# A change to a kernel

A Trainium2 kernel in raw Bass. Each change is traced through the code before it is run; then its result is given, and at the end why.

## The inputs

From the reference program:

~~~python
D_MODEL = 1024
BATCH = 1
SEQ = 512
DEPTH = 2
HEAD_DIM = 64
BLOCK = 128
DIFF_HEADS = 6
DIFF_QK_DIM = HEAD_DIM // 2
DIFF_V_DIM = HEAD_DIM
DIFF_WIDTH = DIFF_HEADS * DIFF_V_DIM
GMLP_GROUPS = 4
GMLP_GROUP_DIM = 64
GMLP_WIDTH = GMLP_GROUPS * GMLP_GROUP_DIM
CHUNK = 128
SWA_HEADS = 6
SWA_KV_HEADS = 2
SWA_GROUP = SWA_HEADS // SWA_KV_HEADS
SWA_WIDTH = SWA_HEADS * HEAD_DIM
WINDOW = 128
MIX_WIDTH = DIFF_WIDTH + GMLP_WIDTH + SWA_WIDTH
IN_SIZES = (DIFF_HEADS * 2 * DIFF_QK_DIM, DIFF_HEADS * 2 * DIFF_QK_DIM, DIFF_WIDTH,
            GMLP_WIDTH, GMLP_WIDTH,
            SWA_WIDTH, SWA_KV_HEADS * HEAD_DIM, SWA_KV_HEADS * HEAD_DIM)
IN_WIDTH = 384 + 384 + 384 + 256 + 256 + 384 + 128 + 128
D_FF = ((-(-8 * D_MODEL // 3) + 255) // 256) * 256
PLE_DIM = 256
N_ATTN_HEADS = DIFF_HEADS + SWA_HEADS
ALIBI_MAX_EXP = 8.0
EPS = 1e-6
NEG_INF = -1e30
RET_HEADS = 4
RET_DK = 128
RET_DV = 128
RET_CHUNK = 128
RET_THETA = 10000.0
DIL_HEADS = 8
DIL_DH = 64
def setup_inputs(seed=0):
    out = dict(first_inputs(seed))
    for name, value in second_inputs(seed + 1).items():
        if name != "x":
            out[name + "_2"] = value
    return out
def setup_inputs(seed=0):
    import zlib
    import numpy as np
    out = dict(_drawn_inputs(seed))
    spreads = {}
    factors = {'lam_q2': 6.723,
     'gmlp_ln_b': 4.587,
     'swa_sinks': 5.18,
     'g_ple_gate': 3.877,
     'ffn_pre_norm_2': 4.539,
     'gla_b_a_2': 5.654,
     'ffn_post_norm_2': 4.741}
    for name, (base, spread) in spreads.items():
        noise = np.random.default_rng([zlib.crc32(name.encode()), seed]).standard_normal(out[name].shape)
        drawn = base * np.exp(spread * noise) if base else spread * noise
        out[name] = __import__('jax').numpy.asarray(drawn.astype(out[name].dtype))
    for name, factor in factors.items():
        out[name] = (out[name] * factor).astype(out[name].dtype)
    return out
~~~

## The kernel

This version passes the check below. Parts that the changes do not touch are left out, as marked.

~~~python
import math
from contextlib import ExitStack
import numpy as np
import concourse.bass as bass
from concourse import mybir
F32 = mybir.dt.float32
F32R = mybir.dt.float32r
I32 = mybir.dt.int32
ACT = mybir.ActivationFunctionType
ALU = mybir.AluOpType
AX = mybir.AxisListType
P = 128
D = 1024
S = 512
# ... lines 15 to 22 left out
PLAIN, PAIRS_ST = 10, 17
BLOCK = UNIT // 2
A11, A12, S1, S3, S2, S4, A22 = range(7)
B11, T1, T2, B21, B22, T3, T4 = range(7)
# ... lines 27 to 89 left out
def program(nc, x_in, p_in, weights, cols_in, gmlp_in, dist_in, ident_in, rotary_in,
# ... lines 91 to 93 left out
    with ExitStack() as ctx:
# ... lines 95 to 110 left out
        w_lo, w_sum = sb_shared("w_lo", [P, RING, UNIT], F32, F32R)
# ... lines 112 to 151 left out
        bank = ctx.enter_context(nc.psum_tensor("bank", [P, 8, 512], F32))
# ... lines 153 to 207 left out
        st_sum, st_hi, st_lo = sem("st_sum"), sem("st_hi"), sem("st_lo")
# ... lines 209 to 264 left out
        FIRST = [sum(a + b for a, b in WORK[:n]) for n in range(len(WORK) + 1)]
        UNIT_SLOT, UNIT_EARLY = {}, {}
        for s in range(9, 18):
            last = 8 * (s - 8) - 1
            UNIT_SLOT[s] = max(n for n in range(SLOTS) if FIRST[n] <= last and sum(WORK[n]))
# ... lines 270 to 308 left out
        PT_ACT = [sum(pt_by_act(q) for q in range(p + 1)) for p in range(PAIRS)]
# ... lines 310 to 330 left out
        B_FIRST = [sum(a + b for a, b in B_WORK[:n]) for n in range(len(B_WORK) + 1)]
# ... lines 332 to 419 left out
        class Pairs:
            def __init__(self, name):
# ... lines 422 to 431 left out
                wide = lambda t: t.rearrange("p a (b c) -> p (a b) c", c=S // 2)
                late = [wide(mvl[:, m + j:m + j + 2, :]) for j in (0, 2)]
                self.both = {B21: mvh[:, m:m + 4, :]}
                split = lambda j: mvh[:, m:m + 4, :].rearrange("p k (j c) -> p j k c", j=2)[:, j]
                def homes(y, big, scr):
                    ys = [wide(y[:, 2 * j:2 * j + 2, :]) for j in range(1, 4)]
                    tail = [wide(big[:, FT + 2 * j:FT + 2 * j + 2, :]) for j in range(3)]
                    return {B11: ys[0], T3: ys[1], T1: ys[2], B21: tail[0], B22: tail[1], T2: tail[2],
                            T4: wide(scr[:, 6:8, :])}
                self.full, self.low = homes(y, big, scr), homes(y_r, big_r, scr_r)
# ... lines 442 to 444 left out
                self.high = {B11: wide(scr_r[:, 8:10, :]), T1: tabs[0], T2: tabs[1]}
                self.high.update({B21: split(0), B22: late[0], T3: self.low[B21], T4: self.low[B22]})
                self.low.update({B21: split(1), B22: late[1]})
# ... lines 448 to 455 left out
            def sum(self, form, n=1):
                return self.block(w_sum, form, n)
            def raw(self, p, row, half):
                return w_raw[:, (self.slot0 + 2 * (p % 2) + row) % RING, half * BLOCK:(half + 1) * BLOCK]
            def chain_bank(self, p):
                return banks[4 if p % 2 else 6]
            def side_bank(self, p):
                return banks[7 if not self.wide(p) else 1 if p % 2 else 3]
            def wide(self, p):
                return 0 < p < PAIRS_ST - 1
            def left_bank(self, p):
                return banks[0 if p % 2 else 2]
            def right(self, p):
                return self.side_bank(p)[:, 0:S // 2] if self.wide(p) else self.side_bank(p)[:, S // 2:S]
# ... lines 470 to 753 left out
        def _(act):
# ... lines 755 to 873 left out
            def ffn_in(name):
# ... lines 875 to 879 left out
                def form_high(form):
                    order = (B11, T1, T2, T3, B22, B21, T4)
# ... lines 882 to 885 left out
                def high(form, src, more=1):
                    nc.scalar.activation(st.hi(form), src, ACT.Copy).then_inc(st_hi, more)
                def raw_high(t, p, form, row, half, more=1):
                    act.wait_ge(st_loaded[p % 2][row], t * 16 + st.loads0[p % 2] + 16 * (p // 2 + 1))
                    high(form, st.raw(p, row, half), more)
                def sum_high(t, q, form, more=1):
                    act.wait_ge(st_sum, t * 8 + st.sum0 + 4 * q + (S1, S2, S4, S3).index(form) + 1)
                    high(form, st.sum(form), more)
# ... lines 894 to 911 left out
                def period(t, p):
# ... lines 913 to 922 left out
                    if p == 1:
                        silu_pair(t, 0)
                        sum_high(t, 1, S4)
# ... lines 926 to 950 left out
                    if q < PAIRS_ST:
                        sum_high(t, q, S2)
                        product_done(t, p, 5)
                        raw_high(t, q, A12, 0, 1)
# ... lines 955 to 957 left out
                    if p:
                        silu_pair(t, p)
                        if q < PAIRS_ST:
                            sum_high(t, q, S4)
# ... lines 962 to 965 left out
                def first_high(form, n, more=1):
                    act.wait_ge(st_sum, st.sum0 + n)
                    high(form, st.sum(form), more)
                for s in range(PLAIN - RING):
# ... lines 970 to 974 left out
                    if s == 5:
                        form_high(T1)
                        form_high(T2)
# ... lines 978 to 984 left out
                first_high(S2, 3, 2)
                raw_high(0, 0, A12, 0, 1)
                first_high(S4, 4)
                act.wait_ge(unit_done, L.u0 + PLAIN)
                form_high(B21)
# ... lines 990 to 1311 left out
        def _(dve):
# ... lines 1313 to 1382 left out
            def enter_halves(name, gain, norm, update, beside):
                L = lin[name]
                low_weights(L.u0 + 1)
                def low(k, half):
                    at = part(half)
                    dve.wait_ge(mv_hi, L.m0 + KT * half + k + 1)
                    nc.vector.scalar_tensor_tensor(out=mvl[:, k, at], in0=x[:, k, at], scalar=col(gain, k),
                                                   in1=mvh[:, k, at].bitcast(F32), op0=ALU.mult,
                                                   op1=ALU.subtract).then_inc(mv_lo, 1)
                for half in range(2):
                    spread_ready(norm, half)
                    for k in range(KT + 1):
# ... lines 1395 to 1398 left out
                        if k:
                            low(k - 1, half)
# ... lines 1401 to 1418 left out
            def enter_mixed(l):
                L, gain, mixed = lin[f"b_post_in{l}"], f"b_post{l}", add_mix(l)
                def low(k):
                    dve.wait_ge(mv_hi, L.m0 + k + 1)
                    nc.vector.scalar_tensor_tensor(out=mvl[:, k, :], in0=x[:, k, :], scalar=col(gain, k),
                                                   in1=mvh[:, k, :].bitcast(F32), op0=ALU.mult,
                                                   op1=ALU.subtract).then_inc(mv_lo, 1)
                for k in range(KT - 1):
                    mixed(k)
                low(0)
                low(1)
                mixed(KT - 1)
                for k in range(2, KT):
                    low(k)
            def ffn_in(name):
# ... lines 1434 to 1447 left out
                        out=out, in0=x[:, k, :].rearrange("p (a c) -> p a c", c=S // 2),
                        scalar=col(name[:-1].replace("a_ffn_in", "a_pre_ffn").replace("_in", "") + name[-1], k),
                        in1=banks[BCAST][:, :].rearrange("p (a c) -> p a c", c=S // 2), op0=ALU.mult, op1=ALU.mult)
                    if k == 3:
                        last.then_inc(form_sum, 1)
                    if k == KT - 1:
                        last.then_inc(dve_chain, 1)
                        chain.n += 1
                def form_low(form):
                    order = (B11, T1, T2, B21, B22, T3, T4)
                    dve.wait_ge(form_hi, st.form0 + order.index(form) + 1)
                    nc.vector.tensor_tensor(st.low[form], st.full[form], st.high[form].bitcast(F32),
                                            ALU.subtract).then_inc(form_lo, 1)
                def low(form, src, more, n=1):
                    nc.vector.tensor_tensor(st.lo(form, n), src, st.hi(form, n).bitcast(F32),
                                            ALU.subtract).then_inc(st_lo, more)
                def high_ready(t, q, n):
                    dve.wait_ge(st_hi, t * 14 + st.hi0 + 7 * q + n)
                def summed(t, q, form, a, b):
                    nc.vector.tensor_tensor(st.sum(form), a, b, ALU.add).then_inc(st_sum, 1)
                def sum_ready(t, q, n):
                    dve.wait_ge(st_sum, t * 8 + st.sum0 + 4 * q + n)
                def product_done(t, p, n):
                    dve.wait_ge(st_prod, t * 14 + st.prod0 + 7 * p + n)
                def first_sum(t, q):
                    dve.wait_ge(st_loaded[q % 2][1], t * 16 + st.loads0[q % 2] + 16 * (q // 2 + 1))
                    summed(t, q, S1, st.raw(q, 1, 0), st.raw(q, 1, 1))
                def second_sum(t, q):
                    sum_ready(t, q, 1)
                    summed(t, q, S2, st.sum(S1), st.raw(q, 0, 0))
                def fourth_sum(t, q):
                    sum_ready(t, q, 2)
                    summed(t, q, S4, st.sum(S2), st.raw(q, 0, 1))
                def third_sum(t, q):
                    summed(t, q, S3, st.raw(q, 0, 0), st.raw(q, 1, 0))
                def hidden(t, p):
                    product_done(t, p + 1, 3)
                    dve.wait_ge(silu_done, t * 2 + st.f0 + p + 1)
                    dve.wait_ge(st_u, t * 2 + st.u_0 + p + 1)
                    dst = big[:, bass.ds(t * 2 + PLAIN // 2 + p, 1), :].rearrange("p a b -> p (a b)")
                    nc.vector.scalar_tensor_tensor(out=dst, in0=st.chain_bank(p)[:, :], scalar=-1.0,
                                                   in1=g1[:, p % 2, :], op0=ALU.mult,
                                                   op1=ALU.mult).then_inc(hidden_ready, 1)
                def down_low(i):
                    dve.wait_ge(mv_hi, lin[name.replace("in", "out")].m0 + i + 1)
                    at = hidden_slot(name) + i
                    nc.vector.tensor_tensor(mvl[:, at, :], big[:, i, :], mvh[:, at, :].bitcast(F32),
                                            ALU.subtract).then_inc(mv_lo, 1)
                def last_half(t, p):
                    product_done(t, p, 7)
                    chained = st.chain_bank(p)
                    nc.vector.tensor_tensor(chained[:, S // 2:S], chained[:, 0:S // 2], fifth[:, p % 2, :],
                                            ALU.add).then_inc(st_u, 1)
                def period(t, p):
                    q = p + 1
                    more = q < PAIRS_ST
                    if p == 1:
                        high_ready(t, q, 1)
                        low(S3, st.sum(S3), 1)
                    if more:
                        high_ready(t, q, 2)
                        low(A11, st.raw(q, 0, 0), 1)
                        product_done(t, p, 2)
                        first_sum(t, q)
                    else:
                        down_low(0)
                        down_low(1)
                    if p:
                        hidden(t, p - 1)
                        high_ready(t, q, 3 if p == 1 else 4)
                        low(A22, st.raw(p, 1, 1), 1 if more else 2)
                    if more:
                        product_done(t, p, 4)
                        second_sum(t, q)
                        sum_ready(t, q, 2)
                        if p > 1:
                            low(S1, st.sum(S1, 2), 2, 2)
                        elif p:
                            high_ready(t, q, 4)
                            low(S1, st.sum(S1), 1)
# ... lines 1528 to 1543 stand in the diff
                        halves = lambda a: a.rearrange("p (j c) -> p j c", j=2)
                        g, b = halves(g1[:, p % 2, :]), halves(parted[:, (p + 1) % 2, :])
                        nc.vector.tensor_tensor(g, st.sides(p, 0), b, ALU.add).then_inc(gate_begun, 1)
                        fourth_sum(t, q)
                        dve.wait_ge(gate_begun, t * 2 + (PAIRS_ST - 2) * st.i + p)
                        gate = g1[:, p % 2, 0:S // 2]
                        nc.vector.tensor_tensor(gate, st.left_bank(p)[:, S // 2:S], gate, ALU.add).then_inc(bank_free, 1)
                    else:
                        nc.vector.tensor_tensor(g1[:, p % 2, :], st.side_bank(p)[:, :], parted[:, (p + 1) % 2, :],
                                                ALU.add).then_inc(bank_free, 1)
                        if more:
# ... lines 1555 to 1564 stand in the diff
                    for k in range(KT):
                        normal(k)
                        if k == 1:
                            unit(4)
                    full = st.full
                    dve.wait_ge(dve_chain, chain.n)
                    nc.vector.tensor_tensor(full[T1], full[B11], full[T3], ALU.subtract).then_inc(form_sum, 1)
                    unit(5)
                    dve.wait_ge(form_sum, st.form0 + 2)
                    nc.vector.scalar_tensor_tensor(out=full[T2], in0=full[T1], scalar=-1.0, in1=full[B22], op0=ALU.mult,
                                                   op1=ALU.subtract).then_inc(form_sum, 1)
                    nc.vector.tensor_tensor(full[T3], full[B22], full[T3], ALU.subtract).then_inc(form_sum, 3)
                    dve.wait_ge(form_sum, st.form0 + 3)
                    nc.vector.scalar_tensor_tensor(out=full[T4], in0=full[T2], scalar=-1.0, in1=full[B21], op0=ALU.mult,
                                                   op1=ALU.subtract).then_inc(form_sum, 1)
                    unit(6)
                    form_low(B11)
                    form_low(T1)
                    unit(7)
                    high_ready(0, 0, 2)
                    low(A11, st.raw(0, 0, 0), 2)
                    first_sum(0, 0)
                    third_sum(0, 0)
                    form_low(T2)
                    dve.wait_ge(unit_done, L.u0 + PLAIN - 1)
                    second_sum(0, 0)
                    dve.wait_ge(st_sum, st.sum0 + 3)
                    summed(0, 0, S4, st.sum(S2), st.raw(0, 0, 1))
                    high_ready(0, 0, 4)
                    low(S1, st.sum(S1, 2), 2, 2)
                    unit(8)
                    high_ready(0, 0, 7)
                    low(A12, st.raw(0, 0, 1), 1)
                    high_ready(0, 0, 8)
                    low(S2, st.sum(S2, 2), 2, 2)
                    unit(9)
                    for form in (B21, B22, T3, T4):
                        form_low(form)
                    period(0, 0)
                    period(0, 1)
                    pair_loop(dve, 2, PAIRS_ST - 2, period)
                    period(0, PAIRS_ST - 2)
                    period(0, PAIRS_ST - 1)
                    hidden(0, PAIRS_ST - 1)
                tail()
            def ffn_out(name):
                L, slot0 = lin[name], hidden_slot(name)
                def body(t, s):
                    dve.wait_ge(mv_hi, t * RING + L.m0 + s + 1)
                    src = big[:, bass.ds(t * RING + s, 1), :].rearrange("p a b -> p (a b)")
                    nc.vector.tensor_tensor(mvl[:, slot0 + s % 4, :], src, mvh[:, slot0 + s % 4, :].bitcast(F32),
                                            ALU.subtract).then_inc(mv_lo, 1)
                if name[0] == "a":
                    dve.wait_ge(p_hi, int(name[-1]) + 1)
                    nc.vector.tensor_tensor(mvl[:, 4:6, :], y[:, 0:2, :], mvh[:, 4:6, :].bitcast(F32),
                                            ALU.subtract).then_inc(p_lo, 1)
                for f in range(4, 6):
                    body(0, f)
                with dve.Fori(0, (FT - 6) // RING) as t:
                    for j in range(RING):
                        body(t, 6 + j)
            def window_low(l, b):
                dve.wait_ge(mv_hi, moved(l, f"w{b}") + 1)
                nc.vector.tensor_tensor(window_cat(mvl, b), banks[OUT][:, 0:3 * P].rearrange("p (a b) -> p a b", b=P),
                                        window_cat(mvh, b).bitcast(F32), ALU.subtract).then_inc(mv_lo, 1)
            def mixer_unit(s):
                L, m = lin["b_mix_in0"], B_TILES[s]
                src, i = banks[LIN[s % 4 if s < B_DENSE else s % 2]], s - 4
                dve.wait_ge(unit_done, L.u0 + s + 1)
                if not 0 <= i < 16:
                    nc.vector.tensor_tensor(big[:, m, :], src[:, :], rstd_b[:, :], ALU.mult).then_inc(bank_free, 1)
                    return
                cos, sin, step = (2, 3, 32) if i < 8 else (0, 1, 64)
                dve.wait_ge(tables_scaled, 2 if i < 8 else 4)
                ge(dve, rotated, i - 1)
                for p0 in range(0, P, 2 * step):
                    for a, b in ((p0, p0 + step), (p0 + step, p0)):
                        nc.vector.tensor_tensor(swapped[b:b + step, i % 2, :], src[a:a + step, :],
                                                y[a:a + step, sin, :], ALU.mult)
                nc.vector.tensor_tensor(big[:, m, :], src[:, :], y[:, cos, :], ALU.mult).then_inc(bank_free, 1)
# ... lines 1645 to 2120 left out
        def _(pe):
# ... lines 2122 to 2138 left out
            def wide(name):
                L = lin[name]
                mixed = name.startswith("b_mix_out")
                def body(t, s):
                    slot = (L.u0 + s) % RING
                    pe.wait_ge(w_lo_ready, t * RING + L.u0 + s + 1)
                    bank = mix_bank(int(name[-1]), s) if mixed else banks[LIN[s % 4]]
                    if not mixed:
                        pe.wait_ge(bank_free, t * RING + L.e0 + s - 3)
                    for k in range(8):
                        last = three(bank, slot, k, k, k == 0, k == 7)
                    last.then_inc(unit_done, 1)
                return L, body
# ... lines 2152 to 2188 left out
            def halves(norm, product):
                for half in range(2):
                    for i in range(SPLIT_FROM, KT):
                        for k in range(KT):
                            last = product(i, k, half)
# ... lines 2194 to 2200 left out
            def from_x(name, beside=None, units=None, after=None):
                L, body = wide(name)
# ... lines 2203 to 2269 left out
                    for k in range(KT - 3, KT):
                        if j == 0:
                            pe.wait_ge(mv_lo, m0 + k + 1)
                        of_x(j, k)
                    if j == 0:
                        sum_squares(name)
                    if j == 2:
                        spread(name)
                done = RING
                if name in SPLIT_PRE:
                    done = RING + 1
                    pe.wait_ge(w_hi_ready, L.u0 + done)
                    pe.wait_ge(bank_free, L.e0 + done - 4)
                    low_last(banks[LIN[RING % 4]], L.u0 + RING, range(KT), True).then_inc(unit_done, 1)
                if in_pairs(name):
                    rest(L, body, done, 1)
                    s = L.n - 1
                    pe.wait_ge(w_lo_ready, L.u0 + s + 1)
                    pe.wait_ge(bank_free, L.e0 + s - 3)
                    for i in range(KT):
                        k = (hidden_slot(name) + i) % KT
                        last = three(banks[LIN[s % 4]], (L.u0 + s) % RING, k, k, i == 0, i == KT - 1)
                        if i == 3:
                            last.then_inc(mv_free, 1)
                    last.then_inc(unit_done, 1)
                    paired_units(name)
                    return
                if beside is None and units is None:
                    rest(L, body, RING)
                    return
                for s in range(RING, units or L.n):
                    if s >= done:
                        body(0, s)
                    if beside is not None:
                        beside(s)
            def paired_units(name):
                L, st = lin[name], Pairs(name)
                def product(t, p, bank, weight, n_hi, n_lo, form, begin, more=1):
                    if p == 0:
                        order = (B11, T1, T2, B21, B22, T3, T4)
                        pe.wait_ge(form_hi, st.form0 + order.index(form) + 1)
                        pe.wait_ge(form_lo, st.form0 + order.index(form) + 1)
                    pe.wait_ge(st_hi, t * 14 + st.hi0 + 7 * p + n_hi)
                    high, low = st.high[form], st.low[form]
                    both = st.both[form] if form in st.both and st.wide(p) else None
                    if both is not None:
                        whole = bank
                    for k in range(4):
                        w = st.hi(weight)[:, k * P:(k + 1) * P]
                        if both is not None:
                            nc.tensor.matmul(whole, w, both[:, k, :], start=(begin and k == 0), stop=False, skip_group_check=True)
                            continue
                        nc.tensor.matmul(bank, w, high[:, k, :], start=(begin and k == 0), stop=False,
                                         skip_group_check=True)
                        nc.tensor.matmul(bank, w, low[:, k, :], start=False, stop=False, skip_group_check=True)
                    pe.wait_ge(st_lo, t * 14 + st.lo0 + 7 * p + n_lo)
                    bank = bank[:, 0:S // 2] if both is not None else bank
                    for k in range(4):
                        w = st.lo(weight)[:, k * P:(k + 1) * P]
                        last = nc.tensor.matmul(bank, w, high[:, k, :], start=False, stop=(k == 3),
                                                skip_group_check=True)
                    last.then_inc(st_prod, more)
                def fourth(t, p, more=1):
                    pe.wait_ge(st_u, t * 2 + st.u_0 + p + 1)
                    product(t, p + 1 if p else 0, st.chain_bank(p)[:, 0:S // 2], A22, 4 if p else 11, (2 if p == PAIRS_ST - 1 else 3) if p else 11, T4,
                            False, more)
                def copied(t, p, n):
                    pe.wait_ge(st_copy, t * 6 + st.copy0 + 3 * p + n)
                def period(t, p):
                    chained, left, right = st.chain_bank(p)[:, 0:S // 2], st.side_bank(p)[:, 0:S // 2], st.right(p)
                    fifth_at, third_at = right, right
                    if st.wide(p):
                        left = st.left_bank(p)[:, :]
                    if p == 1:
                        pe.wait_ge(bank_free, st.g0)
                    elif p:
                        pe.wait_ge(hidden_ready, t * 2 + st.f0 + p - 1)
                        pe.wait_ge(bank_free, t * 2 + st.g0 + p - 1)
                    product(t, p, chained, A11, 2, 1 if p < 2 else 2, B11, True)
                    product(t, p, fifth_at, S1, 3 if p < 2 else 4, 2 if p == 1 else 4, T1, True, 1 if p else 2)
# ... lines 2350 to 2358 stand in the diff
                for p in range(2):
                    period(0, p)
                pair_loop(pe, 2, PAIRS_ST, period)
                down_first(name.replace("in", "out"), lambda: fourth(0, PAIRS_ST - 1, 3))
            def down_first(name, fourth_last):
                L, st, at = lin[name], Pairs(name.replace("out", "in")), hidden_slot(name)
                slot = L.u0 % RING
                def high(n):
                    w = w_hi[:, slot, n * P:(n + 1) * P]
                    nc.tensor.matmul(banks[BACK[n]][:, :], w, mvh[:, at, :], start=True, stop=False)
                    nc.tensor.matmul(banks[BACK[n]][:, :], w, mvl[:, at, :], start=False, stop=False)
                def low(n):
                    return nc.tensor.matmul(banks[BACK[n]][:, :], w_lo[:, slot, n * P:(n + 1) * P], mvh[:, at, :],
                                            start=False, stop=False)
                pe.wait_ge(w_hi_ready, L.u0 + 1)
                pe.wait_ge(mv_lo, L.m0 + 1)
                pe.wait_ge(bank_free, st.g0 + PAIRS_ST - 1)
                high(0)
                high(1)
                pe.wait_ge(w_lo_ready, L.u0 + 1)
                low(0)
                low(1)
                for n in (2, 5):
                    high(n)
                    low(n)
                fourth_last()
                pe.wait_ge(hidden_ready, st.f0 + PAIRS_ST - 1)
                high(3)
                low(3)
                pe.wait_ge(bank_free, L.e0 - 1)
                high(4)
                low(4)
                pe.wait_ge(bank_free, L.e0)
                high(7)
                low(7)
                pe.wait_ge(hidden_ready, st.f0 + PAIRS_ST)
                high(6)
                low(6).then_inc(unit_done, 1)
            def rest(L, body, done, tail=0):
                head = (L.n - tail - done) % RING
                for i in range(done, done + head):
                    body(0, i)
                turns = (L.n - tail - done - head) // RING
                if turns:
                    with pe.Fori(0, turns) as t:
                        for j in range(RING):
                            body(t, done + head + j)
            def last_mixed(l):
                L, i = lin[f"b_mix_out{l}"], KT - 1
                pe.wait_ge(w_lo_ready, L.u0 + i + 1)
                for k in range(KT):
                    last = three(mix_bank(l, i), (L.u0 + i) % RING, k, k, k == 0, k == KT - 1)
                    if k == RING - 1:
                        last.then_inc(mixed_free, 1)
                last.then_inc(unit_done, 1)
            def gla_out():
                L, body = wide("b_mix_out1")
                def of_cat(j, k):
                    last = three(mix_bank(1, j), (L.u0 + j) % RING, k, k, k == 0, k == KT - 1)
                    if k == KT - 1:
                        last.then_inc(unit_done, 1)
                pe.wait_ge(gla_normed, 2 * GLA_H)
                pe.wait_ge(state_ready, 7 * GLA_H)
                for k in range(KT - 3):
                    pe.wait_ge(mv_lo, L.m0 + k + 1)
                    for j in range(min(k, RING)):
                        of_cat(j, k)
                    if k < RING:
                        pe.wait_ge(w_lo_ready, L.u0 + k + 1)
                        for i in range(k + 1):
                            of_cat(k, i)
                for j in range(RING):
                    for k in range(KT - 3, KT):
                        if j == 0:
                            pe.wait_ge(mv_lo, L.m0 + k + 1)
                        of_cat(j, k)
                for i in range(RING, KT - 1):
                    if i == RING:
                        pe.wait_ge(bank_free, lin["b_mix_in1"].e0 + 25)
                    body(0, i)
# ... lines 2439 to 2809 left out
            def attention_tail(l):
# ... lines 2811 to 2818 left out
                def product(i, k, half):
                    if k == 0 and half == 0:
                        pe.wait_ge(w_lo_ready, out.u0 + i + 1)
                    n = i + 3 * half
                    if k == 0 and half:
                        pe.wait_ge(y_scaled, 11 * l + BACK_A.index(BACK_A[n]) + 1)
                    return three(banks[BACK_A[n]], (out.u0 + i) % RING, k, k, k == 0, k == KT - 1, half)
                halves(f"a_out{l}", product)
            def gate_units(l):
                L = lin[f"a_gate{l}"]
                def product(i, k, half):
                    if k == 0 and half == 0:
                        pe.wait_ge(w_lo_ready, L.u0 + i + 1)
                    n = i + 3 * half
                    if k == 0:
                        pe.wait_ge(bank_free, L.e0 + n - 3)
                    return three(banks[LIN[n % 4]], (L.u0 + i) % RING, k, k, k == 0, k == KT - 1, half)
                halves(f"a_ple{l}", product)
# ... lines 2837 to 2973 left out
            for l in range(LAYERS):
                from_x(f"b_pre_in{l}", after=None if l else "a_ple1")
                down(f"b_pre_out{l}")
                if l == 0:
# ... lines 2978 to 2981 left out
                    body = wide("b_mix_out0")[1]
# ... lines 2983 to 3110 left out
~~~

## The check

Each version is built for the chip and then run in the instruction-level simulator with its race detector on. The run must end, and the outputs must be finite and agree with the reference within bounds. A version can fail by a data race, a semaphore race, a deadlock, NaN or inf, wrong values, a read of memory that it has not written, or a refusal by the build. The simulator fills memory that was never written with NaN and refuses most reads of bytes that still belong to an earlier tile.

## Change 1, to the kernel above

~~~diff
--- before.py
+++ after.py
@@ -1528,16 +1528,18 @@
                         else:
                             high_ready(t, q, 3)
                             low(S1, st.sum(S1), 1)
+                            last_half(t, p)
                             high_ready(t, q, 4)
                             low(A22, st.raw(p, 1, 1), 2)
-                        high_ready(t, q, 6)
-                        low(A12, st.raw(q, 0, 1), 1)
+                            high_ready(t, q, 5)
+                            low(S2, st.sum(S2), 1)
+                        if p:
+                            high_ready(t, q, 6)
+                            low(A12, st.raw(q, 0, 1), 1)
                     else:
                         low(S3, st.sum(S3), 2)
                         down_low(2)
                         down_low(3)
-                    if p == 0:
-                        last_half(t, p)
                     product_done(t, p, 6)
                     dve.wait_ge(st_copy, t * 6 + st.copy0 + 3 * p + 3)
                     if st.wide(p):
@@ -1555,10 +1557,16 @@
                             fourth_sum(t, q)
                     if p:
                         last_half(t, p)
+                    if p == 0:
+                        high_ready(t, q, 6)
+                        low(A12, st.raw(q, 0, 1), 1)
                     if more:
                         third_sum(t, q)
                         high_ready(t, q, 7)
-                        low(S2, st.sum(S2, 2), 2, 2)
+                        if p:
+                            low(S2, st.sum(S2, 2), 2, 2)
+                        else:
+                            low(S4, st.sum(S4), 1)
                 def tail():
                     for s in range(4):
                         unit(s)
@@ -2350,9 +2358,9 @@
                     if p:
                         fourth(t, p - 1)
                     copied(t, p, 1)
-                    product(t, p, chained, S2, 5 if p else 6, 7, T2, False)
+                    product(t, p, chained, S2, 5 if p else 6, 5 if p == 1 else 7, T2, False)
                     copied(t, p, 2)
-                    product(t, p, left, A12, 6 if p else 7, 5, B21, st.wide(p))
+                    product(t, p, left, A12, 6 if p else 7, 6 if p == 1 else 5, B21, st.wide(p))
                     product(t, p, third_at, S4, 7 if p else 8, 7, B22, False)
                     copied(t, p, 3)
                     product(t, p, chained, S3, 8 if p else 4, (4, 8)[p] if p < 2 else 11, T3, False)
~~~

### Trace

1. The diff, hunk by hunk.
 - Vector `period`, p == 0 branch (the `else` after `if p > 1 / elif p`): `last_half(t, p)` moves in between `low(S1)` and `low(A22)`. A `low(S2, st.sum(S2), 1)` behind `high_ready(t, q, 5)` is added. `low(A12)` becomes `if p`. Touched: `st_prod`, `st_hi`, `st_u`, `st_lo`, `chain_bank(0)` = banks[6], `fifth`, w_lo.
 - Vector, later: the old `if p == 0: last_half` goes; `low(A12)` for p == 0 now follows the gate work.
 - Vector, end: for p == 0 the closing `low(S2, …, 2, 2)` becomes `low(S4, st.sum(S4), 1)`.
 - TensorE `period`: the `n_lo` of the S2 product becomes 5 for p == 1, and that of A12 becomes 6 for p == 1.

2. Count of `st_lo` for q = 1, which is filled by vector `period(0, 0)` and the head of `period(0, 1)`.
 Before: A11 (1), S1 (2), A22 with more 2 (4), A12 (5), S2+S4 by `low(S2, st.sum(S2, 2), 2, 2)` (7).
 After: A11 (1), S1 (2), A22 (4), S2 (5), A12 (6), S4 (7).
 The A22 written there is `st.raw(p, 1, 1)` of pair 0, and its `more` 2 counts one extra; it was 2 already. The total is still 7. In `period(0, 1)`, `low(S3, st.sum(S3), 1)` makes 8, A11 of pair 2 makes 9, and so on, unchanged.
 TensorE needs at p = 1: A11 1, S1 2, S2 now 5 (S2 is fifth), A12 now 6 (A12 is sixth), S4 7, S3 8. Each count covers its own item. The T4 call, `fourth(t, 0)`, uses `product(t, 1 if … else 0, …)`: with p = 0 it takes pair 0, `n_hi` 11, `n_lo` 11.

3. Does `fourth(0, 0)` with `n_lo` 11 still mean A22 written? Its base is `st.lo0 + 11` = 7 + 4, that is four into q = 1: A11, S1, A22 by 2. This is still 4 after the change, since A22 stays third. Its `n_hi` 11 is 7 + 4, and the vector waits `high_ready(t, q, 4)` before A22's low: consistent. This closes on the order of `low(S1)`, `low(A22)`, `low(S2)`.

4. Which high counts do the new lows need? TensorE at p = 1 uses n_hi: A11 2, S1 3, S2 5, A12 6, S4 7, S3 8. These constants are for q = 1: S3 of pair 0 is the first (`high_ready(t, q, 1)` in `period(0, 1)` precedes `low(S3, st.sum(S3), 1)`, with t·14 + hi0 + 7·2 + 1, that is 7 + 8 relative to q = 1).
 So S2 is high at 5, A12 at 6 and S4 at 7. The added lines wait 5 before S2, 6 before A12, 7 before S4. Each matches. The scalar `period` prints `sum_high(t, q, S2)`, `product_done(t, p, 5)`, `raw_high(t, q, A12, 0, 1)`, then `if p: silu_pair … sum_high(t, q, S4)`; for p = 0, S4's high is in `period(0, 1)`: `if p == 1: silu_pair(t, 0); sum_high(t, 1, S4)`.

5. Is there a cycle through that last fact? Vector `period(0, 0)` ends on `high_ready(0, 1, 7)`, which is S4's high, issued by scalar in `period(0, 1)` after `silu_pair(t, 0)`. The old code waited for the same 7 at the same place, behind `third_sum`, so that tail wait is not new. `silu_pair(0)` needs gate work that vector does in `period(0, 0)` before that point (`bank_free` from the side-bank add). That line stands before the tail wait.

6. Is S2's sum there when vector reaches its new low? `second_sum(t, q)` runs under `product_done(t, p, 4)` before, followed by `sum_ready(t, q, 2)`. So `st.sum(S2)` is written and waited for. Scalar's `sum_high(t, q, S2)` waits `st_sum` at index 2. Its position: after it scalar waits `product_done(t, p, 5)`. What precedes it in scalar `period` is left out (lines 926 to 950); it is known that A22's high (4) is before it and that old vector waited 6 here, a later high of the same scalar stream.

7. Moved `last_half(t, 0)`: it waits `product_done(t, 0, 7)`. Is 7 reachable before vector does later work? The product order of TensorE at p = 0: A11 (`more` 1), S1 with `1 if p else 2` (3), then `fourth` is skipped, S2, A12, S4, S3 in turn: 4, 5, 6, 7. So 7 is S3 of pair 0, the last printed product of `period(0, 0)`.
 That makes vector wait for all of TensorE's `period(0, 0)` before A22's low. What does TensorE need for S2 to S3? `st_lo` 7, 5, 7, 4 of pair 0, all supplied before `period(0, 0)`: A11 2, S1+S3 2 (4), A12 (5), S2+S4 (7). `st_hi` to 8, supplied by scalar's head; the vector head already waits `high_ready(0, 0, 8)`. `form_lo` for T4 is supplied at the head too.

8. `copied(0, 0, 1)`, `(…, 2)`, `(…, 3)`: these are `st_copy`, from scalar (its lines are left out). Copy 3 stands before S3. Does scalar wait on something vector now does later than `last_half`? Visible scalar waits in `period`: `sum_high(t, q, S2)` needs `second_sum`, which is before; `product_done(t, p, 5)` is TensorE; `raw_high(A12)` needs a load. `sum_high` of S1 needs `first_sum`, before. The A22 high (n = 4) is `raw_high`-like and needs a load.
 Vector's own `product_done(t, p, 6)` and `st_copy … + 3` stand there as a pair of waits. In old code `last_half(0, 0)` stood directly before those two waits, and it waits 7, which TensorE reaches only after `copied(0, 0, 3)`. So copy 3 did not depend on vector work after old `last_half`. What moved behind it is only `low(A22)` and `low(A12)`, plus S2's low.

9. Could scalar's copies depend on those lows through a write-after-read on w_hi or w_lo? Scalar's high overwrites need TensorE products (`product_done(t, p, 5)` before A12's high), not `st_lo`, in the printed lines. A wait of scalar on `st_lo` is not printed. So no cycle shows there.

10. Overwrite of the low buffers. `low(S2)` for q = 1 writes `st.lo(S2)`, still read by pair 0's S2 product (product 4). Old code protected S2's low by `product_done(t, p, 6)` and 7. New: it follows `last_half`, whose wait is `product_done(0, 0, 7)` on the same vector queue. All of pair 0's S1, S2, A12, S4, S3 products are done by then. `low(A12)` now follows that too.
 A22's low slot is read by `fourth(0, 0)`, later. The first A22 write has no earlier reader among this linear's paired products. This explains the hoist of `last_half` as the guard.

11. Does `low(S4, st.sum(S4), 1)` have its sum? For p = 0, `wide(0)` is false (`0 < p`), so the `else` branch runs, with `if more: fourth_sum(t, q)` before `last_half`'s old place. S4's high (7) waits `st_sum` index 3, so `high_ready(…, 7)` implies it.
 `third_sum` in between writes S3's sum, a separate slot; pair 0's S3 sum was consumed at the head.

12. `st_u` and bank 6. `last_half(0)` writes `chain_bank(0)[:, 256:512]` from `[:, 0:256]` and `fifth[:, 0]`. TensorE's next writer of bank 6 is `fourth(0, 0)`, behind `st_u` + 1; an earlier `st_u` can let that start sooner, while its low products still wait for `n_lo` 11. The S3 product is complete by count 7. `fifth` is written by scalar or vector copies; 7 lies behind `copied(0, 0, 3)`. `fourth` then accumulates T4 into the lower half while vector has read it: ordered by `st_u`. Scalar's left-out access to bank 6 cannot be traced, though previous `last_half` was at nearly the same moment.

13. TensorE at p = 1: `product(A11)`, `product(S1)`, `fourth(0, 0)`, `copied(1, 1)`, S2. Before, `wait hidden/bank_free st.g0` at p == 1 is `bank_free` only. `bank_free` of p = 0's gate add comes after vector's `product_done(0, 6)`; TensorE p = 1 A11 needs `st_lo` 1, S1 needs 2: issued before `last_half`. Does `fourth(0, 0)` need A22's low: issued after `last_half`, no TensorE p = 1 dependency, as 7 is in p = 0. S2 needs 5, A12 6, both in vector `period(0, 0)`. Vector's `high_ready(0, 1, 6)` for A12 needs scalar `raw_high(A12)`, behind `product_done(0, 5)`; met. No cycle.
 S4 needs 7, behind scalar's S4 high, behind `silu_pair(0)`; whose `product_done`-like waits are left out, but its place is unchanged.

14. `st_lo` as a semaphore: S2 now 5 and A12 6 all come from the vector queue in order, so a count has one meaning. p ≥ 2 keeps 7 and 5: for p = 1, `period(0, 1)` still goes through `if p:` A12 and the paired S2+S4 low. Operands are the same tensors with n = 1, a form used already (`low(S1, st.sum(S1), 1)`).

15. Weighing. The counts agree, the overwrite of S2's low is closed by `product_done(t, p, 7)` inside the hoisted `last_half`, and no printed wait closes a cycle. The riskiest access is the early `low(S2)`; that line closes it. Residual risk lies in scalar's left-out copy and silu lines. A pass is forecast.

Verdict before the run: it passes the check (chance of passing: 80 in 100).

### Result

The version failed with a data race.

~~~text
RaceCondition: Single-core race (core 0)
READ(w_lo_as_51) without proper synchronization with prior op WRITE(w_lo) which is DVE instruction #467, but this READ is only synchronized with DVE instructions through #463.
Prior Instruction I-7870 : DVE TensorTensor wait:S[st_hi]>=12 out=[dt.float32r@w_lo_set+2048:[[4096, 128], [1, 512]]] in=[dt.float32@w_lo_as_51_set+2048:[[4096, 128], [1, 512]], dt.float32@w_hi_set+2048:[[4096, 128], [1, 512]]] op=AluOpType.subtract  update:S[st_lo]++1
Current Instruction I-7875 : DVE TensorTensor wait:S[st_sum]>=6 out=[dt.float32@w_lo_as_51_set+2560:[[4096, 128], [1, 512]]] in=[dt.float32@w_lo_as_51_set+2048:[[4096, 128], [1, 512]], dt.float32@w_raw_set+2560:[[4096, 128], [1, 512]]] op=AluOpType.add  update:S[st_sum]++1
~~~

## Trying a fix

The prior write, with `S[st_hi]>=12` (7 + 5), is the added `low(S2, st.sum(S2), 1)` for q = 1. It reads `w_lo_as_51` at 2048 and writes `w_lo` at the same offset: `sum` and the low share bytes, so the low replaces the sum. The current read waits `S[st_sum]>=6` (4 + 2), adds raw weights and writes 2560, slot S4 = 5: `fourth_sum(0, 1)`, issued later in `period(0, 0)`. It needs the whole sum of S2 and would get only its remainder. A wait alone would order it onto wrong values. The repair must put S2's low after `fourth_sum` has read, yet before A12's low, so that counts 5 and 6 hold. The late p == 0 block gives that place, with `sum_ready(t, q, 3)` proving the read complete. S4's low has no later sum reader.

~~~diff
--- before.py
+++ after.py
@@ -1532,6 +1532,4 @@
                             high_ready(t, q, 4)
                             low(A22, st.raw(p, 1, 1), 2)
-                            high_ready(t, q, 5)
-                            low(S2, st.sum(S2), 1)
                         if p:
                             high_ready(t, q, 6)
@@ -1559,4 +1557,7 @@
                         last_half(t, p)
                     if p == 0:
+                        sum_ready(t, q, 3)
+                        high_ready(t, q, 5)
+                        low(S2, st.sum(S2), 1)
                         high_ready(t, q, 6)
                         low(A12, st.raw(q, 0, 1), 1)
~~~

`fourth_sum` now reads the intact sum, and its completion is waited for before the overwrite. The `st_lo` order stays A11 1, S1 2, A22 4, S2 5, A12 6, S4 7, so the TensorE counts still match. Vector needs nothing from TensorE's pair 1 for the S2 and A12 lows, so no printed cycle arises. The remaining risk is a left-out wait, likely in the reload of `w_raw`, that still takes count 5 for A12's low. Chance of passing: 82 in 100.

The patched version passed the check.

The run confirms that the order fault is gone; the patched version was not run on a chip. S4 is now built from the intact S2 sum, so this is a cure. The early S2 low is given up: for p == 0 it stands behind product 6, copy 3 and the gate add. The hoisted `last_half` and both TensorE counts stay. No run tested `sum_ready(t, q, 3)` alone. The forecast's `w_raw` reload wait was a guess at left-out lines.

## Why change 1 failed

The rule comes from `sb_shared`: an in-place low ends the life of its sum, so every reader of the sum comes first. Before the change, `high_ready(t, q, 7)` gave that order, since S4's high waits for `fourth_sum`.

A chip would be harmed (not run). The Trainium skill's Vector engine page says one DVE op in between removes a stale same-engine read; the gate add stands there, so the harm is the order itself.

The trace in hindsight. Step 11 went wrong. It asked whether `low(S4, st.sum(S4), 1)` had its sum, and quoted `fourth_sum`, but never asked whether that sum's input `st.sum(S2)` was still intact after the new low. Step 6 likewise checked only that S2's sum existed before the low, and step 10 looked for readers of `st.lo(S2)` in TensorE alone. Its guard is also misplaced: `second_sum`, behind `product_done(t, p, 4)`, already overwrites those bytes, so the hoisted `last_half` is not what protects pair 0's S2 low. Step 15 repeats this guard and wrongly calls the early `low(S2)` closed. The unchecked assumption was that low and sum blocks are separate.

Step 11 also puts `fourth_sum` before `last_half`'s old place; for p == 0 that place was above `product_done(t, p, 6)`, so `fourth_sum` comes after it. Step 4 also names S3 "of pair 0": `st_hi` index 7·2 + 1 equals 7 + 8, the S3 of pair 1. The `st_lo` counts of step 2 recount correctly, and the patched version keeps them; they bear on TensorE, not on this fault.

To carry over. When a change splits or moves forward an operation that overwrites its source in place through a shared buffer, list every reader of the old contents on every engine, including the same one, and check that each has finished its read before the overwrite.
